# A change to a kernel

A Trainium2 kernel in Tile. Each change is traced through the code before it is run; then its result is given, and at the end why.

## The inputs

From the reference program:

~~~python
D_MODEL = 1024
BATCH = 1
SEQ = 512
DEPTH = 2
GRID_W = 64
CTX_LEN = 256
EPS = 1e-6
N_MOD = 6
HEAD_DIM = 64
N_Q_HEADS = D_MODEL // 128
N_KV_HEADS = N_Q_HEADS // 4
Q_GROUP = N_Q_HEADS // N_KV_HEADS
Q_W = N_Q_HEADS * HEAD_DIM
KV_W = N_KV_HEADS * HEAD_DIM
Q_BLOCK = 128
ROPE_THETA = 10000.0
ROPE_AXIS_DIM = HEAD_DIM // 2
ROPE_FREQS = ROPE_AXIS_DIM // 2
GMLP_CHUNK = 128
GMLP_GROUPS = 4
GMLP_WIDTH = D_MODEL // 2
GMLP_GROUP_W = GMLP_WIDTH // GMLP_GROUPS
GLA_HEADS = 4
GLA_QK_W = D_MODEL // 4
GLA_V_W = D_MODEL // 2
GLA_DK = GLA_QK_W // GLA_HEADS
GLA_DV = GLA_V_W // GLA_HEADS
GLA_RANK = 16
GLA_TAU = 16.0
GLA_CHUNK = 64
FFN_HIDDEN = 128 * ((8 * D_MODEL // 3 + 127) // 128)
CONV_WIDTH = 3
IN_SPLITS = (GMLP_WIDTH, GMLP_WIDTH, Q_W, KV_W, KV_W, GLA_QK_W, GLA_QK_W, GLA_V_W, GLA_RANK, GLA_RANK, GLA_V_W, D_MODEL, D_MODEL, D_MODEL)
IN_WIDTH = sum(IN_SPLITS)
kernel_name = "hybrid_gated_branch_diffusion_block"
~~~

The reference program's inputs, by name, type and shape:

~~~text
x: float32 [1, 512, 1024]
c: float32 [1, 1024]
ctx: float32 [1, 256, 1024]
c_ctx: float32 [1024]
w_ada: float32 [2, 1024, 6144]
b_ada: float32 [2, 6144]
norm1_g: float32 [2, 1024]
norm2_g: float32 [2, 1024]
w_in: float32 [2, 1024, 6432]
q_norm_g: float32 [2, 64]
k_norm_g: float32 [2, 64]
gmlp_norm_g: float32 [2, 512]
w_spatial: float32 [2, 4, 128, 128]
b_spatial: float32 [2, 4, 128]
w_alpha2: float32 [2, 2, 16, 256]
b_alpha: float32 [2, 2, 256]
gla_norm_g: float32 [2, 512]
w_br_a: float32 [2, 512, 1024]
w_br_b: float32 [2, 512, 1024]
w_br_c: float32 [2, 512, 1024]
w_out: float32 [2, 1024, 1024]
w_ffn_up: float32 [2, 1024, 5632]
conv_w: float32 [2, 3, 5632]
conv_b: float32 [2, 5632]
w_ffn_down: float32 [2, 2816, 1024]
final_norm_g: float32 [1024]
~~~

## The kernel

This version passes the check below.

~~~python
import math
from contextlib import ExitStack
import numpy as np
import concourse.bass as bass
import concourse.tile as tile
from concourse import mybir
from concourse._compat import with_exitstack
F32 = mybir.dt.float32
F32R = mybir.dt.float32r
I32 = mybir.dt.int32
AF = mybir.ActivationFunctionType
ALU = mybir.AluOpType
PSUM = bass.MemoryType.PSUM
P = 128
D = 1024
KT = 8
TX = 512
TC = 256
TA = TX + TC
EPS = 1e-6
HID = 2816
NH = HID // P
GELU_C = 0.7978845608028654
GELU_A = 0.044715
RS2 = 0.7071067811865476
SWAP = [(i + 16) % 32 for i in range(32)]
C_N1, C_N2, C_BADA, C_QG, C_QGP, C_KG, C_KGP, C_GMG, C_BAL, C_GLG, C_CW, C_CB = (
    0, 8, 16, 64, 65, 66, 67, 68, 72, 76, 80, 80 + 132)
C_LAYER = 80 + 132 + 44
C_FNG = 2 * C_LAYER
C_EPS = C_FNG + 8
C_EPS4 = C_EPS + 1
NCV = C_EPS + 2
FB_W = (416, 512, 256)
@with_exitstack
def hybrid_kernel(ctx: ExitStack, tc: tile.TileContext, A: dict, out: bass.AP):
    nc = tc.nc
    V, S, G, TE = nc.vector, nc.scalar, nc.gpsimd, nc.tensor
    cnt = [0]
    ph = ["init"]
    pace = [None, None]
    def opened(name, bufs=1, **kw):
        cm = tc.tile_pool(name=name, bufs=bufs, **kw)
        return cm, cm.__enter__()
    def close(cm):
        cm.__exit__(None, None, None)
    def T(pl, shape, tag, dt=F32, bufs=None):
        cnt[0] += 1
        return pl.tile(shape, dt, tag=tag, name=f"{ph[0]}__{tag}_{cnt[0]}", **({} if bufs is None else {"bufs": bufs}))
    cp = ctx.enter_context(tc.tile_pool(name="const", bufs=1))
    wp = ctx.enter_context(tc.tile_pool(name="w", bufs=1))
    tp = ctx.enter_context(tc.tile_pool(name="tmp", bufs=1))
    hp = ctx.enter_context(tc.tile_pool(name="h", bufs=1))
    def tmp(w=TA, dt=F32):
        return T(tp, [P, w], "t", dt, bufs=4)
    def ftmp(w=TA, dt=F32):
        return T(tp, [P, w], "f", dt, bufs=2)
    ident = T(cp, [P, P], "ident")
    G.dma_start(out=ident, in_=A["ident"])
    cv = T(cp, [P, NCV], "cv")
    G.dma_start(out=cv, in_=A["cvec"])
    ones = T(cp, [P, 3, P], "ones")
    G.dma_start(out=ones, in_=A["ones"])
    mods = [T(cp, [P, 48, 2], f"mods{l}") for l in range(2)]
    amod = T(cp, [P, 8, 2], "amod")
    def wload(src, n=D):
        raw = T(wp, [P, D], "wr", bufs=4)
        nc.sync.dma_start(out=raw[:, :n], in_=src)
        return raw
    def ada_load(pl, src, nb):
        w = T(pl, [P, D], "wa", bufs=nb)
        nc.sync.dma_start(out=w, in_=src)
        return w
    def ada_tile(pl, cond, l, j, nb=2):
        w = ada_load(pl, A["w_ada"][l, j], nb)
        for i in range(2):
            junk = T(pl, [P, D], "junk", dt=mybir.dt.bfloat16, bufs=1)
            V.scalar_tensor_tensor(junk, w, 1.0, cond[:, i, :], ALU.mult, ALU.mult, accum_out=mods[l][:, j, i:i + 1])
    def ada(pl, cond, l, chunks, nb=2):
        for ch in chunks:
            for kt in range(KT):
                old, ph[0] = ph[0], f"ada{l}"
                with tc.issue_after(pace[0].ins):
                    ada_tile(pl, cond, l, ch * 8 + kt, nb)
                    if kt == KT - 1:
                        ada_bias(l, ch)
                ph[0] = old
                yield
    def first_mod(psf, k):
        raw = ada_load(condp, A["w_ada0"][k], 6)
        ps = T(psf, [P, 512], "fb")
        for q in range(KT):
            TE.matmul(out=ps[0:2, 0:P], lhsT=condT[:, 0, q, :], rhs=raw[:, q * P:(q + 1) * P],
                      start=(q == 0), stop=(q == KT - 1))
        b = C_BADA
        m = mods[0]
        with ExitStack() if k == 0 else tc.issue_after(pace[0].ins):
            ada_tile(condp, cond, 0, 8 + k, 6)
        S.activation(m[:, 8 + k, :], m[:, 8 + k, :], AF.Identity, bias=cv[:, b + 8 + k:b + 9 + k])
        V.scalar_tensor_tensor(amod[:, k, :], m[:, 8 + k, :], 1.0, cv[:, C_N1 + k:C_N1 + k + 1].to_broadcast([P, 2]),
                               ALU.add, ALU.mult)
        shr = T(xin, [2, P], "shr", bufs=2)
        S.copy(out=shr, in_=ps[0:2, 0:P])
        yield
        TE.transpose(ps[:, 256:258], shr, ident[0:2, 0:2])
        S.activation(m[:, k, :], ps[:, 256:258], AF.Identity, bias=cv[:, b + k:b + k + 1])
        yield
    def ada_bias(l, ch):
        c0 = l * C_LAYER + C_BADA + ch * 8
        m = mods[l][:, ch * 8:ch * 8 + 8, :]
        V.tensor_tensor(out=m, in0=m, in1=cv[:, c0:c0 + 8].unsqueeze(2).to_broadcast([P, 8, 2]), op=ALU.add)
    def drain(gen, n=None):
        while n is None or n > 0:
            if next(gen, "end") == "end":
                return
            if n is not None:
                n -= 1
    def ranges(W):
        return [(0, 0, TX)] if W == TX else [(0, 0, TX), (1, TX, TA)]
    def colmm(ps, lhsT, rhs, W):
        for _, a, b in ranges(W):
            TE.matmul(out=ps[:, a:b], lhsT=lhsT, rhs=rhs[:, a:b], start=True, stop=True)
    def rstd_of(ps, n):
        y0 = tmp()
        S.activation(y0[:, :n], ps, AF.Abs_reciprocal_sqrt, bias=cv[:, C_EPS:C_EPS + 1])
        y2 = tmp()
        S.activation(y2[:, :n], y0[:, :n], AF.Square, scale=RS2)
        V.scalar_tensor_tensor(y2[:, :n], ps, EPS, y2[:, :n], ALU.add, ALU.mult)
        V.scalar_tensor_tensor(y0[:, :n], y2[:, :n], 1.5, y0[:, :n], ALU.subtract, ALU.mult, reverse0=True)
        return y0
    def acc_sq(ss, first, x):
        n = x.shape[-1]
        if first:
            S.activation(ss[:, :n], x, AF.Square)
        else:
            sq = tmp()
            S.activation(sq[:, :n], x, AF.Square)
            V.tensor_tensor(out=ss[:, :n], in0=ss[:, :n], in1=sq[:, :n], op=ALU.add)
    def norm_r(ss, n, psb, tag):
        ps = T(psb, [P, 512], tag)
        TE.matmul(out=ps[:, :n], lhsT=ones[:, 0, :], rhs=ss[:, :n], start=True, stop=True)
        return rstd_of(ps[:, :n], n)
    def htiles():
        return ([T(hp, [P, TA], "hh", F32R, bufs=8) for _ in range(KT)],
                [T(hp, [P, TA], "hl", F32R, bufs=8) for _ in range(KT)])
    def set_amod(l, gcol, scale_ch):
        c = l * C_LAYER + gcol
        V.scalar_tensor_tensor(amod, mods[l][:, scale_ch * 8:scale_ch * 8 + 8, :], 1.0,
                               cv[:, c:c + 8].unsqueeze(2).to_broadcast([P, 8, 2]), ALU.add, ALU.mult)
    def h_tile(l, x, k, rg, r, shift_ch, h):
        i, a, b = rg
        n = b - a
        t = tmp()
        sh = mods[l][:, shift_ch * 8 + k, i:i + 1]
        hi, lo = h[0][k][:, a:b], h[1][k][:, a:b]
        V.scalar_tensor_tensor(t[:, :n], x[:, a:b], amod[:, k, i:i + 1], r[:, :n], ALU.mult, ALU.mult)
        S.activation(hi, t[:, :n], AF.Identity, bias=sh)
        return V.scalar_tensor_tensor(lo, t[:, :n], sh, hi.bitcast(F32), ALU.add, ALU.subtract)
    def split(hi, lo, src):
        S.copy(out=hi, in_=src)
        return V.tensor_tensor(out=lo, in0=src, in1=hi.bitcast(F32), op=ALU.subtract)
    def wsplit(raw, n):
        wh = T(wp, [P, 512], "wh", F32R, bufs=4)
        wl = T(wp, [P, 512], "wl", F32R, bufs=4)
        pace[1] = split(wh[:, :n], wl[:, :n], raw)
        return wh, wl
    def wsplits(raw, K, keep=None):
        if keep is not None:
            hi, lo = [T(*keep[:3], F32R, bufs=keep[3])[:, :K * P] for _ in range(2)]
            cuts = [(a, min(a + 512, K * P)) for a in range(0, K * P, 512)]
            for a, b in cuts:
                split(hi[:, a:b], lo[:, a:b], raw[:, a:b])
            return [(hi[:, a:b], lo[:, a:b]) for a, b in cuts]
        return [wsplit(raw[:, k0 * P:min(k0 + 4, K) * P], min(4, K - k0) * P) for k0 in range(0, K, 4)]
    def mm3(ps, w, k, K, hi, lo, rg):
        c = (k % 4) * P
        a_h, a_l = w[k // 4][0][:, c:c + P], w[k // 4][1][:, c:c + P]
        f, e = (k == 0), (k == K - 1)
        for _, a, b in rg:
            TE.matmul(out=ps[:, a:b], lhsT=a_h, rhs=hi[k][:, a:b], start=f, stop=False)
            TE.matmul(out=ps[:, a:b], lhsT=a_h, rhs=lo[k][:, a:b], start=False, stop=False)
        for _, a, b in rg:
            TE.matmul(out=ps[:, a:b], lhsT=a_l, rhs=hi[k][:, a:b], start=False, stop=e)
    def mtile_g(psb, raw, K, hi, lo, rg):
        ps = T(psb, [P, 1024], "big")
        if isinstance(rg, int):
            rg = ranges(rg)
        w = wsplits(raw, K)
        for k in range(K):
            mm3(ps, w, k, K, hi, lo, rg)
            if k % 2 == 1 and k < K - 1:
                yield
        return ps
    def mtile(*a):
        g = mtile_g(*a)
        while True:
            try:
                next(g)
            except StopIteration as e:
                return e.value
    def gelu2(dst, ps, t):
        S.activation(t, ps, AF.Square)
        V.scalar_tensor_tensor(t, t, 1.0 / GELU_A, ps, ALU.add, ALU.mult)
        S.activation(t, t, AF.Tanh, scale=GELU_C * GELU_A)
        V.scalar_tensor_tensor(dst, t, 1.0, ps, ALU.add, ALU.mult)
    spill, xsp = A["spill"], A["xsp"]
    ph[0] = "start"
    cond_cm, condp = opened("cond0")
    x_cm, xin = opened("xin")
    condT = T(xin, [P, 2, KT, 2], "condT")
    nc.sync.dma_start(out=condT[:, 0], in_=A["condT"])
    xres = []
    for k in range(KT):
        t = T(xin, [P, TA], "xin", bufs=8)
        nc.sync.dma_start(out=t, in_=A["xc"][:, k, :])
        xres.append(t)
    S.activation(condT[:, 1], condT[:, 0], AF.Tanh, scale=0.5)
    warm = T(xin, [P, 2], "warm")
    S.activation(warm, condT[:, 1, 0, :], AF.Abs_reciprocal_sqrt)
    V.scalar_tensor_tensor(condT[:, 0], condT[:, 1], 1.0, condT[:, 0], ALU.add, ALU.mult)
    V.tensor_scalar(out=condT[:, 0], in0=condT[:, 0], scalar1=0.5, scalar2=None, op0=ALU.mult)
    h = htiles()
    psf_cm, psf = opened("psf0", bufs=8, space=PSUM)
    ss = T(xin, [P, TA], "ss")
    for k in range(KT):
        acc_sq(ss, k == 0, xres[k])
    cond = T(condp, [P, 2, D], "cond")
    onef = T(xin, [P, P], "onef")
    G.memset(onef, 1.0)
    for i in range(2):
        for q0 in (0, 4):
            pc = T(psf, [P, 512], "fb")
            for q in range(q0, q0 + 4):
                dg = T(xin, [P, P], "dg", bufs=8)
                V.tensor_scalar(out=dg, in0=ident, scalar1=condT[:, 0, q, i:i + 1], scalar2=None, op0=ALU.mult)
                TE.matmul(out=pc[:, (q - q0) * P:(q - q0 + 1) * P], lhsT=onef, rhs=dg, start=True, stop=True)
            S.copy(out=cond[:, i, q0 * P:(q0 + 4) * P], in_=pc)
    rr = []
    for l in range(2):
        W = TA if l == 0 else TX
        ntx = 6 if l == 0 else 4
        lc = l * C_LAYER
        hh, hl = h
        ph[0] = f"L{l}fb"
        def h_next(k, rg):
            return h_tile(l, xres[k], k, rg, rr[rg[0]], 0, h)
        vs_cm, vsp = opened("vst%d" % l, side="right")
        vst = [T(vsp, [P, 256], "vst", F32R, bufs=6) for _ in range(6)]
        qgs = T(vsp, [P, 2], "qgs")
        gv_cm, gvp = opened("gv%d" % l, side="right")
        gv = [T(gvp, [P, 512], "gv", bufs=6) for _ in range(6)]
        atok = [T(gvp, [P, 32], "atok", bufs=6) for _ in range(6)]
        al_cm, alp = opened("al%d" % l, side="right")
        wsp = T(alp, [P, 4, P], "wsp")
        bsp = T(alp, [P, 4, P], "bsp")
        v2 = [T(alp, [P, 512], "v2", bufs=6) for _ in range(ntx)]
        ssv = T(alp, [P, 24], "ssv")
        def v_part(tok):
            t = tmp()
            gelu2(v2[tok], v2[tok], t[:, :512])
            for g in range(4):
                j = ftmp()
                S.activation(j[:, :P], v2[tok][:, g * P:(g + 1) * P], AF.Square,
                             accum_out=ssv[:, tok * 4 + g:tok * 4 + g + 1])
        if l == 1:
            psf_cm, psf = opened("psf1", bufs=8, space=PSUM)
        order = (0, 1, 2) if l == 0 else (1, 0, 2)
        for gi in order:
            n = FB_W[gi]
            toks = range(ntx if gi == 1 else 6)
            begin = gi == order[0]
            if begin and l == 0:
                ada0 = ada(condp, cond, 0, (2,), 6)
                fm = [first_mod(psf, k) for k in range(KT)]
                rr = [norm_r(ss[:, a:b], b - a, psf, "fb") for i, a, b in ranges(TA)]
                next(fm[0])
                next(fm[0])
            if gi == 2:
                for tk in toks:
                    a, b = tk * P, (tk + 1) * P
                    ps = T(psf, [P, 512], "fb")[:, :n]
                    for k in range(KT):
                        wh, wl = [w_[:, (k % 2) * n:(k % 2 + 1) * n] for w_ in w[k // 2]]
                        TE.matmul(out=ps, lhsT=hh[k][:, a:b], rhs=wh, start=(k == 0), stop=False)
                        TE.matmul(out=ps, lhsT=hh[k][:, a:b], rhs=wl, start=False, stop=False)
                        TE.matmul(out=ps, lhsT=hl[k][:, a:b], rhs=wh, start=False, stop=(k == 7))
                    if tk % 2:
                        S.copy(out=gv[tk][:, 256:512], in_=ps)
                    else:
                        V.tensor_copy(out=gv[tk][:, 256:512], in_=ps)
                continue
            pss = [T(psf, [P, 512], "fb")[:, :n] for _ in toks]
            for k in range(KT):
                if k % 2 == 0:
                    raw = wload(A["w_fb%d" % gi][l, :, k * n:(k + 2) * n], 2 * n)
                wh, wl = wsplit(raw[:, (k % 2) * n:(k % 2 + 1) * n], n)
                if begin and l == 0:
                    for rg in ranges(W):
                        pace[0] = h_next(k, rg)
                    for k_ in ((1, 2, 1) if k == 0 else (k + 2, k + 1)):
                        if k_ < KT:
                            next(fm[k_])
                elif gi == 0 and l == 1:
                    h_next(k, (1, TX, TA))
                if begin and l == 1 and k == 4:
                    rr.append(norm_r(sss[1], TC, psf, "fb"))
                for tk in toks:
                    a, b = tk * P, (tk + 1) * P
                    TE.matmul(out=pss[tk], lhsT=hh[k][:, a:b], rhs=wh[:, :n], start=(k == 0), stop=False)
                    TE.matmul(out=pss[tk], lhsT=hh[k][:, a:b], rhs=wl[:, :n], start=False, stop=False)
                    TE.matmul(out=pss[tk], lhsT=hl[k][:, a:b], rhs=wh[:, :n], start=False, stop=(k == 7))
                pace[0] = pace[1]
                if l == 0 and gi == 1:
                    drain(ada0, 1)
                if l == 1 and k % 2 == 0:
                    drain(ada1, 1)
            if begin:
                with tc.issue_after(pace[1].ins):
                    V.tensor_scalar(out=qgs, in0=cv[:, lc + C_QG:lc + C_QG + 2], scalar1=0.125, scalar2=None,
                                    op0=ALU.mult)
                nc.sync.dma_start(out=wsp, in_=A["wsp"][l])
                nc.sync.dma_start(out=bsp, in_=A["bsp"][l])
                if l == 0:
                    nc.sync.dma_start(out=A["csp"], in_=cond[0:1])
            if gi == 0:
                close(x_cm)
            if order.index(gi) == 1:
                w = []
                for k in range(0, KT, 4):
                    w += wsplits(wload(A["w_fb2"][l, :, k * FB_W[2]:(k + 4) * FB_W[2]]), KT)
            for tk in toks:
                ps = pss[tk]
                if gi == 0:
                    S.copy(out=atok[tk], in_=ps[:, 128:160])
                    v4 = vst[tk].rearrange("p (a b) -> p a b", b=64)
                    src = ps[:, 0:128].rearrange("p (a b) -> p a b", b=64)
                    split(v4[:, 0:4:3, :], v4[:, 1:3, :], src)
                    V.tensor_copy(out=gv[tk][:, 0:256], in_=ps[:, 160:416])
                elif tk % 2:
                    S.copy(out=v2[tk], in_=ps)
                else:
                    V.tensor_copy(out=v2[tk], in_=ps)
        for tk in range(ntx):
            v_part(tk)
        close(psf_cm)
        if l == 0:
            close(cond_cm)
        psb_cm, psb = opened("psb%d" % l, bufs=3, space=PSUM)
        psm_cm, psm = opened("psm%d" % l, bufs=2, space=PSUM)
        yp_cm, yp = opened("y%d" % l)
        def ytile():
            return T(yp, [P, W], "y", F32R, bufs=12), T(yp, [P, W], "y", F32R, bufs=12)
        ph[0] = f"L{l}gla"
        yc_h, yc_l = [], []
        gla_cm, gp = opened("gla%d" % l)
        a1T = T(gp, [32, TA], "a1T")
        w2 = T(gp, [32, 4, P], "w2")
        G.dma_start(out=w2, in_=A["w2"][l])
        amask = T(gp, [P, 2, P], "amask", I32)
        G.dma_start(out=amask, in_=A["amask"])
        smask = T(gp, [P, TA], "smask", mybir.dt.bfloat16)
        G.memset(smask, 1.0)
        G.memset(smask[:, ::64], 0.0)
        at = T(psb, [P, 1024], "big")
        for tk in range(6):
            TE.transpose(at[0:32, tk * P:(tk + 1) * P], atok[tk], ident)
        S.copy(out=a1T, in_=at[0:32, :TA])
        def gla_decay(pair):
            ep, em, dcs = [], [], []
            for hd in (2 * pair, 2 * pair + 1):
                pz = T(psb, [P, 1024], "big")
                colmm(pz, w2[:, hd, :], a1T, TA)
                ba = cv[:, lc + C_BAL + hd:lc + C_BAL + hd + 1]
                e_ = T(gp, [P, TA], "E+", bufs=3)
                z_ = T(gp, [P, TA], "E-", bufs=3)
                S.activation(e_, pz[:, :TA], AF.Abs, bias=ba)
                V.tensor_scalar(out=z_, in0=pz[:, :TA], scalar1=ba, scalar2=0.0, op0=ALU.add, op1=ALU.min)
                S.activation(e_, e_, AF.Exp, scale=-1.0)
                ep.append(e_)
                em.append(z_)
            for z_, e_ in zip(em, ep):
                S.activation(e_, e_, AF.Ln, bias=1.0)
            for z_, e_ in zip(em, ep):
                V.tensor_tensor(out=z_, in0=z_, in1=e_, op=ALU.subtract)
                V.tensor_tensor_scan(z_[0:64], smask[0:64], z_[0:64], 0.0, ALU.mult, ALU.add)
                V.tensor_tensor_scan(z_[64:128, ::-1], smask[64:128], z_[64:128, ::-1], 0.0, ALU.mult, ALU.add)
                S.activation(e_, z_, AF.Exp, scale=1.0 / 16)
                S.activation(z_, z_, AF.Exp, scale=-1.0 / 16)
                dec = T(gp, [P, 12], "dec", bufs=4)
                e3 = e_.rearrange("p (c j) -> p c j", j=64)
                V.tensor_copy(out=dec[0:64], in_=e3[0:64, :, 63])
                V.tensor_copy(out=dec[64:128], in_=e3[64:128, :, 0])
                dcs.append(dec)
            return ep, em, dcs
        first = gla_decay(0)
        ph[0] = f"L{l}gmlp"
        rv = T(alp, [P, 24], "rv")
        rw = T(alp, [P, 24], "rw")
        n4 = ntx * 4
        V.tensor_scalar(out=ssv[:, :n4], in0=ssv[:, :n4], scalar1=1.0 / P, scalar2=4 * EPS, op0=ALU.mult, op1=ALU.add)
        S.activation(rv[:, :n4], ssv[:, :n4], AF.Abs_reciprocal_sqrt)
        S.activation(rw[:, :n4], rv[:, :n4], AF.Square, scale=RS2)
        V.tensor_tensor(out=rw[:, :n4], in0=rw[:, :n4], in1=ssv[:, :n4], op=ALU.mult)
        V.scalar_tensor_tensor(rv[:, :n4], rw[:, :n4], 1.5, rv[:, :n4], ALU.subtract, ALU.mult, reverse0=True)
        for tk in range(ntx):
            V.tensor_tensor(out=v2[tk].rearrange("p (g c) -> p g c", c=P), in0=v2[tk].rearrange("p (g c) -> p g c", c=P),
                            in1=rv[:, tk * 4:tk * 4 + 4].unsqueeze(2).to_broadcast([P, 4, P]), op=ALU.mult)
        ya_h, ya_l = [], []
        def gmlp_u(g):
            pu = mtile(psb, wload(A["w_u"][l, g]), KT, hh, hl, W)
            u2 = tmp()
            t = tmp()
            gelu2(u2[:, :W], pu[:, :W], t[:, :W])
            return u2
        def gmlp_f(g, u2):
            pf = T(psb, [P, 1024], "big")
            for tk in range(ntx):
                TE.matmul(out=pf[:, tk * P:(tk + 1) * P], lhsT=v2[tk][:, g * P:(g + 1) * P], rhs=wsp[:, g, :],
                          start=True, stop=True)
            f = ftmp()
            V.scalar_tensor_tensor(f[:, :W].rearrange("p (n i) -> p n i", i=P), pf[:, :W].rearrange("p (n i) -> p n i", i=P),
                                   cv[:, lc + C_GMG + g:lc + C_GMG + g + 1],
                                   bsp[:, g, :].unsqueeze(1).to_broadcast([P, ntx, P]), ALU.mult, ALU.add)
            V.scalar_tensor_tensor(f[:, :W], f[:, :W], 0.5, u2[:, :W], ALU.mult, ALU.mult)
            hi, lo = ytile()
            split(hi, lo, f[:, :W])
            ya_h.append(hi)
            ya_l.append(lo)
        prev = None
        for g in range(4):
            u2 = gmlp_u(g)
            if prev is not None:
                gmlp_f(g - 1, prev)
            prev = u2
        gmlp_f(3, prev)
        close(al_cm)
        def merge(name, step, gate, yh, yl, mo):
            for m in range(8):
                old, ph[0] = ph[0], f"L{l}{name}"
                pg = yield from mtile_g(psb, wload(A["w_g"][l, gate * 8 + m]), KT, hh, hl, W)
                ph[0] = f"L{l}{name}"
                th = ftmp()
                S.activation(th[:, :W], pg[:, :W], AF.Tanh, scale=0.5)
                ph[0] = old
                yield
                old, ph[0] = ph[0], f"L{l}{name}"
                if m % 2 == 0:
                    raw = wload(A["w_br"][l, gate * 4 + m // 2])
                if len(mo) > 3:
                    drain(*mo[3])
                py = mtile(psb, raw[:, (m % 2) * 512:(m % 2 + 1) * 512], 4, yh, yl, W)
                pace[0] = V.scalar_tensor_tensor(th[:, :W], th[:, :W], 1.0, py[:, :W], ALU.add, ALU.mult)
                if step > 0:
                    pv = T(mo[0], [P, W], "pv", bufs=1)
                    nc.sync.dma_start(out=pv[:, :W], in_=spill[m, :, :W])
                    V.tensor_tensor(out=th[:, :W], in0=th[:, :W], in1=pv[:, :W], op=ALU.add)
                if step < 2:
                    nc.sync.dma_start(out=spill[m, :, :W], in_=th[:, :W])
                else:
                    hi = T(mo[0], [P, W], "m", F32R, bufs=16)
                    lo = T(mo[0], [P, W], "m", F32R, bufs=16)
                    S.activation(hi, th[:, :W], AF.Identity, scale=0.5)
                    V.scalar_tensor_tensor(lo, th[:, :W], 0.5, hi.bitcast(F32), ALU.mult, ALU.subtract)
                    mo[1].append(hi)
                    mo[2].append(lo)
                ph[0] = old
                yield
        fill = merge("mga", 0, 0, ya_h, ya_l, () if l == 0 else (None, None, None, (ada1, 1)))
        ph[0] = f"L{l}gla"
        gb_cm, gb = opened("glb%d" % l, side="right")
        zb = []
        for i in range(2):
            z = T(gb, [P, 4, P], f"zb{i}")
            G.memset(z, 0.0)
            zb.append(z)
        def gla_pair(pair, dk):
            ep, em, dcs = dk
            pq = mtile(psb, wload(A["w_gq"][l, pair]), KT, hh, hl, W)
            qin, kin = ep, em
            for i in range(2):
                for d in range(2):
                    q_ = ep[i][d * 64:d * 64 + 64, :W]
                    V.scalar_tensor_tensor(q_, pq[i * 64:i * 64 + 64, :W], 0.125, q_, ALU.mult, ALU.mult)
            pk = mtile(psb, wload(A["w_gk"][l, pair]), KT, hh, hl, TA)
            kst = []
            for i in range(2):
                for d in range(2):
                    k_ = em[i][d * 64:d * 64 + 64]
                    V.tensor_tensor(out=k_, in0=pk[i * 64:i * 64 + 64, :TA], in1=k_, op=ALU.mult)
                ks = tmp()
                V.tensor_tensor(out=ks.rearrange("p (c j) -> p c j", j=64),
                                in0=kin[i].rearrange("p (c j) -> p c j", j=64),
                                in1=dcs[i].unsqueeze(2).to_broadcast([P, 12, 64]), op=ALU.mult)
                kst.append(ks)
            yield
            kt_, sl, am_ = [], [], [[], []]
            def attend(i):
                for t0, t1 in ((0, 4), (4, 6))[:len(ranges(W))]:
                    n_ = t1 - t0
                    for d in range(2):
                        pa = T(psm, [P, 512], "sm")
                        for tk in range(t0, t1):
                            a, b = tk * P, (tk + 1) * P
                            TE.matmul(out=pa[:, (tk - t0) * P:(tk - t0 + 1) * P],
                                      lhsT=kin[i][d * 64:d * 64 + 64, a:b], rhs=qin[i][d * 64:d * 64 + 64, a:b],
                                      start=True, stop=True)
                        V.copy_predicated(zb[d][:, :n_, :], amask[:, d, :].unsqueeze(1).to_broadcast([P, n_, P]),
                                          pa[:, :n_ * P].rearrange("p (t i) -> p t i", i=P))
                    am = T(gb, [P, n_, P], f"am{t0}", bufs=2)
                    V.tensor_tensor(out=am, in0=zb[0][:, :n_, :], in1=zb[1][:, :n_, :], op=ALU.add)
                    am_[i] += [am[:, j, :] for j in range(n_)]
            for i in range(2):
                pt = T(psb, [P, 1024], "big")
                for tk in range(6):
                    TE.transpose(pt[:, tk * P:(tk + 1) * P], kst[i][:, tk * P:(tk + 1) * P], ident)
                ktok = T(gb, [P, TA], "ktok", bufs=2)
                S.copy(out=ktok, in_=pt[:, :TA])
                kt_.append(ktok)
                sall = T(gb, [P, 12, P], "sall", bufs=2)
                G.memset(sall[0:64, 8, :], 0.0)
                G.memset(sall[64:128, 11, :], 0.0)
                sl.append(sall)
            attend(0)
            yield
            def useg(i, cs_):
                ho = (2 * pair + i) * P
                pu = []
                for par in range(2):
                    pb = T(psm, [P, 512], "sm")
                    for n_, c in enumerate(cs_[par::2]):
                        TE.matmul(out=pb[:, n_ * P:(n_ + 1) * P],
                                  lhsT=kt_[i][par * 64:par * 64 + 64, (c // 2) * P:(c // 2 + 1) * P],
                                  rhs=gv[c // 2][par * 64:par * 64 + 64, ho:ho + P], start=True, stop=True)
                    pu.append(pb)
                return pu
            def step(i, pu, c0, r0, c, cn):
                n_ = (c - c0) // 2
                V.scalar_tensor_tensor(sl[i][r0:r0 + 64, cn, :], sl[i][r0:r0 + 64, c, :], dcs[i][r0:r0 + 64, c:c + 1],
                                       pu[c % 2][r0:r0 + 64, n_ * P:(n_ + 1) * P], ALU.mult, ALU.add)
            def ctx_states(i):
                pu = useg(i, [8, 9, 10, 11])
                for c, cn, c_, cn_ in ((8, 9, 11, 10), (9, 10, 10, 9), (10, 11, 9, 8), (11, 0, 8, 7)):
                    step(i, pu, 8, 0, c, cn)
                    step(i, pu, 8, 64, c_, cn_)
            def x_states(i):
                pu = useg(i, list(range(8)))
                for j in range(7):
                    step(i, pu, 0, 0, j, j + 1)
                    step(i, pu, 0, 64, 7 - j, 6 - j)
            def outp(i):
                hd = 2 * pair + i
                ho = hd * P
                po = T(psb, [P, 1024], "big")
                for tk in range(ntx):
                    TE.matmul(out=po[:, tk * P:(tk + 1) * P], lhsT=gv[tk][:, ho:ho + P], rhs=am_[i][tk],
                              start=True, stop=False)
                    for cc in range(2):
                        c = 2 * tk + cc
                        TE.matmul(out=po[:, c * 64:c * 64 + 64], lhsT=sl[i][:, c, :],
                                  rhs=qin[i][:, c * 64:c * 64 + 64], start=False, stop=(cc == 1))
                sq = tmp()
                S.activation(sq[:, :W], po[:, :W], AF.Square)
                o_s = qin[i]
                V.tensor_scalar(out=o_s[:, :W], in0=po[:, :W], scalar1=cv[:, lc + C_GLG + hd:lc + C_GLG + hd + 1],
                                scalar2=None, op0=ALU.mult)
                return sq
            def onorm(i, sq):
                p2 = T(psb, [P, 1024], "big")
                colmm(p2, ones[:, 2, :], sq, W)
                r = rstd_of(p2[:, :W], W)
                V.tensor_tensor(out=qin[i][:, :W], in0=qin[i][:, :W], in1=r[:, :W], op=ALU.mult)
            def ogate(i):
                hd = 2 * pair + i
                pr = mtile(psb, wload(A["w_r"][l, hd]), KT, hh, hl, W)
                o_s, th = qin[i], kin[i]
                S.activation(th[:, :W], pr[:, :W], AF.Tanh, scale=0.5)
                V.scalar_tensor_tensor(th[:, :W], th[:, :W], 1.0, pr[:, :W], ALU.add, ALU.mult)
                V.scalar_tensor_tensor(o_s[:, :W], o_s[:, :W], 0.5, th[:, :W], ALU.mult, ALU.mult)
                hi, lo = ytile()
                split(hi, lo, o_s[:, :W])
                yc_h.append(hi)
                yc_l.append(lo)
            ctx_states(0)
            yield
            attend(1)
            x_states(0)
            yield
            ctx_states(1)
            yield
            sq0 = outp(0)
            x_states(1)
            yield
            sq1 = outp(1)
            onorm(0, sq0)
            yield
            onorm(1, sq1)
            ogate(0)
            ogate(1)
        for pair in range(2):
            dk = first if pair == 0 else gla_decay(1)
            if pair == 1:
                drain(fill, 3)
            for _ in gla_pair(pair, dk):
                drain(fill, 3)
        drain(fill)
        close(gla_cm)
        close(gb_cm)
        close(gv_cm)
        ph[0] = f"L{l}att"
        yb_h, yb_l = [], []
        att_cm, ap = opened("att%d" % l)
        pre_cm, pp = opened("attp%d" % l)
        cs = T(pp, [P, 2, TX], "cs")
        nc.sync.dma_start(out=cs, in_=A["cs"])
        def qk_rope(ps, W_, g, gp_):
            sq = tmp()
            S.activation(sq[:, :W_], ps[:, :W_], AF.Square)
            sh = tmp()
            V.stream_shuffle(sh[:, :TX], ps[:, :TX], SWAP)
            qn = T(pp, [P, TA], "qn", bufs=2)
            V.scalar_tensor_tensor(qn[:, :TX], ps[:, :TX], g, cs[:, 0, :], ALU.mult, ALU.mult)
            if W_ > TX:
                V.tensor_scalar(out=qn[:, TX:W_], in0=ps[:, TX:W_], scalar1=g, scalar2=None, op0=ALU.mult)
            V.scalar_tensor_tensor(sh[:, :TX], sh[:, :TX], gp_, cs[:, 1, :], ALU.mult, ALU.mult)
            V.tensor_tensor(out=qn[:, :TX], in0=qn[:, :TX], in1=sh[:, :TX], op=ALU.add)
            return qn, sq
        def qk_norm(qn, sq, W_):
            p2 = T(psb, [P, 1024], "big")
            colmm(p2, ones[:, 1, :], sq, W_)
            r = rstd_of(p2[:, :W_], W_)
            V.tensor_tensor(out=qn[:, :W_], in0=qn[:, :W_], in1=r[:, :W_], op=ALU.mult)
        khh = [T(ap, [P, TA], f"khh{i}", F32R) for i in range(2)]
        kl = T(ap, [P, TA], "kl", F32R)
        qst = {}
        def kstack(kn):
            for i in range(2):
                kk, r = khh[i], slice(i * 64, i * 64 + 64)
                for d in range(2):
                    S.copy(out=kk[d * 64:d * 64 + 64], in_=kn[r])
                V.tensor_tensor(out=kl[r], in0=kn[r], in1=kk[r].bitcast(F32), op=ALU.subtract)
        def qstack(t, qn):
            for i in range(2):
                qs = T(ap, [P, W], "qs", F32R, bufs=8)
                r0, r1 = i * 64, 64 - i * 64
                S.copy(out=qs[r0:r0 + 64], in_=qn[r0:r0 + 64, :W])
                V.tensor_tensor(out=qs[r1:r1 + 64], in0=qn[r0:r0 + 64, :W], in1=qs[r0:r0 + 64].bitcast(F32),
                                op=ALU.subtract)
                qst[t, i] = qs
        fill = merge("mgc", 1, 2, yc_h, yc_l, (ap,))
        pend = None
        for t in range(-1, 4):
            if t < 0:
                ps = mtile(psb, wload(A["w_k"][l]), KT, hh, hl, TA)
                now = qk_rope(ps, TA, cv[:, lc + C_KG:lc + C_KG + 1], cv[:, lc + C_KGP:lc + C_KGP + 1])
            else:
                ps = mtile(psb, wload(A["w_q"][l, t]), KT, hh, hl, W)
                now = qk_rope(ps, W, qgs[:, 0:1], qgs[:, 1:2])
            if pend is not None:
                qk_norm(pend[0], pend[1], TA if t == 0 else W)
                if t == 0:
                    kstack(pend[0])
                else:
                    qstack(t - 1, pend[0])
            pend = now
        drain(fill, 4)
        qk_norm(pend[0], pend[1], W)
        qstack(3, pend[0])
        close(pre_cm)
        drain(fill, 4)
        run_cm, rp = opened("attr%d" % l)
        units = [(t, i, qt) for t in range(4) for i in range(2) for qt in range(ntx)]
        ys, prs, pts = {}, {}, {}
        def keys(qt):
            return [(0, TX), (TX, TA)] if qt < 4 else [(TX, TA)]
        def scores(u):
            t, i, qt = u
            r0, q0 = i * 64, qt * P
            kr = keys(qt)
            c0 = kr[0][0]
            qs = qst[t, i]
            ps = T(psb, [P, 1024], "big")
            for a, b in kr:
                TE.matmul(out=ps[:, a:b], lhsT=qs[:, q0:q0 + P], rhs=khh[i][:, a:b], start=True, stop=False)
                TE.matmul(out=ps[:, a:b], lhsT=qs[r0:r0 + 64, q0:q0 + P], rhs=kl[r0:r0 + 64, a:b], start=False, stop=True)
            st = T(rp, [P, 4], "st", bufs=4)
            V.reduce_max(out=st[:, 0:1], in_=ps[:, c0:TA], axis=mybir.AxisListType.X, negate=True)
            pr = T(rp, [P, TA], "pr", bufs=2)
            S.activation(pr[:, c0:TA], ps[:, c0:TA], AF.Exp, bias=st[:, 0:1], accum_out=st[:, 1:2])
            V.reciprocal(out=st[:, 2:3], in_=st[:, 1:2])
            V.tensor_scalar(out=pr[:, c0:TA], in0=pr[:, c0:TA], scalar1=st[:, 2:3], scalar2=None, op0=ALU.mult)
            prs[u] = pr
        def turn(u):
            t, i, qt = u
            k0, qq = keys(qt)[0][0] // P, qt % 2
            if qq == 0:
                pts[t, i, qt // 2] = (T(rp, [P, 6, 256], "pt", F32R, bufs=4), T(rp, [P, 6, 256], "pt", F32R, bufs=4))
            pth, ptl = pts[t, i, qt // 2]
            pr = prs.pop(u)
            for ka in range(k0, 6, 3) if k0 == 0 else (k0,):
                kb = min(ka + 3, 6)
                pt = T(psm, [P, 512], "sm")
                for kt in range(ka, kb):
                    TE.transpose(pt[:, (kt - ka) * P:(kt - ka + 1) * P], pr[:, kt * P:(kt + 1) * P], ident)
                src = pt[:, :(kb - ka) * P].rearrange("p (k q) -> p k q", q=P)
                split(pth[:, ka:kb, qq * P:(qq + 1) * P], ptl[:, ka:kb, qq * P:(qq + 1) * P], src)
        def weigh(u):
            t, i, qt = u
            qh = qt // 2
            k0 = keys(qt)[0][0] // P
            r0, r1 = i * 64, 64 - i * 64
            pth, ptl = pts.pop((t, i, qh))
            pv = T(psm, [P, 512], "sm")
            for kt in range(k0, 6):
                vv = vst[kt][:, i * P:(i + 1) * P]
                TE.matmul(out=pv[:, :256], lhsT=vv, rhs=pth[:, kt, :], start=(kt == k0), stop=False)
                TE.matmul(out=pv[:, :256], lhsT=vv, rhs=ptl[:, kt, :], start=False, stop=(kt == 5))
            if t not in ys:
                ys[t] = T(rp, [P, W], "yraw", bufs=1)
            y = ys[t]
            yo = T(rp, [P, 256], "yo", bufs=1)
            S.copy(out=yo[r0:r0 + 64], in_=pv[r1:r1 + 64, :256])
            V.tensor_tensor(out=y[r0:r0 + 64, qh * 256:qh * 256 + 256], in0=pv[r0:r0 + 64, :256],
                            in1=yo[r0:r0 + 64], op=ALU.add)
            if i == 1 and qt == ntx - 1:
                hi, lo = ytile()
                split(hi, lo, y)
                yb_h.append(hi)
                yb_l.append(lo)
        nu = len(units)
        due = 2.0
        mo = []
        fill_b = merge("mgb", 2, 1, yb_h, yb_l, mo)
        for s in range(nu + 4):
            if s < nu:
                scores(units[s])
            if 0 <= s - 2 < nu:
                turn(units[s - 2])
            if s < nu:
                due += 34 / nu
                while due >= 1.0:
                    if next(fill, "end") == "end":
                        drain(fill_b, 1)
                    due -= 1.0
            if 0 <= s - 4 < nu and units[s - 4][2] % 2 == 1:
                weigh(units[s - 4])
        drain(fill)
        close(run_cm)
        close(att_cm)
        close(vs_cm)
        if l == 0:
            cond_cm, condp = opened("cond1", side="right")
            cond = T(condp, [P, 2, D], "cond")
            nc.sync.dma_start(out=cond, in_=A["csp"][0].partition_broadcast(P))
            ada0 = ada(condp, cond, 0, (4, 3, 5))
            ada1 = ada(condp, cond, 1, (1, 0, 2, 4, 3, 5))
        ph[0] = f"L{l}mgb"
        mp_cm, mp = opened("m%d" % l, side="right")
        mh, ml = [], []
        mo += [mp, mh, ml, (ada0, 2) if l == 0 else (ada1, 1)]
        drain(fill_b)
        close(yp_cm)
        ph[0] = f"L{l}wo"
        x_cm, xpool = opened("x%d" % l)
        xm = [T(xpool, [P, W], "x", bufs=8) for _ in range(KT)]
        rgs = ranges(TA) if l == 0 else [(0, 0, 256), (0, 256, 512)]
        set_amod(l, C_N2, 4)
        h = htiles()
        def resid(m, ps, rg, gate_ch, x0):
            i, a, b = rg
            pace[0] = V.scalar_tensor_tensor(xm[m][:, a:b], ps[:, a:b], mods[l][:, gate_ch * 8 + m, i:i + 1], x0, ALU.mult, ALU.add)
        rr = []
        def two_parts(src, K, ah, al, done, ll, shift_ch, keep, nkeep, late):
            sss = [T(xpool, [P, TX], "ss", bufs=2) for _ in rgs]
            kept = {}
            extra = list(range(2, 2 + nkeep))
            second = [7, 6] + [m for m in range(6) if m not in extra] + extra
            for n_, rg in enumerate(rgs):
                for x_, m in enumerate(range(KT) if n_ == 0 else second):
                    if m in kept:
                        w, ps = kept.pop(m)
                    else:
                        w, ps = wsplits(wload(src(m), K * P), K, keep if n_ == 0 and m in extra else None), None
                    k0 = 0
                    if ps is not None:
                        k0 = K - 1
                    else:
                        ps = T(psb, [P, 1024], "big")
                    if late and n_ == 0 and m == 0:
                        w1, ps1 = wsplits(wload(src(1), K * P), K), T(psb, [P, 1024], "big")
                        for w_, p_ in ((w, ps), (w1, ps1)):
                            for k in range(K - 1):
                                mm3(p_, w_, k, K, ah, al, [rg])
                        kept[1] = w1, ps1
                        k0 = K - 1
                    for k in range(k0, K):
                        mm3(ps, w, k, K, ah, al, [rg])
                    if n_ == 0 and (m >= 6 or m in extra):
                        kept[m] = w, None
                    done(n_, rg, m, ps)
                    acc_sq(sss[n_], x_ == 0, xm[m][:, rg[1]:rg[2]])
                    if n_ == 1 and x_ == 1:
                        rr[:] = [norm_r(sss[0], rgs[0][2] - rgs[0][1], psm, "sm")]
                    if n_ == 1 and x_ >= 4:
                        for k in (2 * x_ - 8, 2 * x_ - 7):
                            if ll is None:
                                final(rgs[0], rr[0], k)
                            else:
                                h_tile(ll, xm[k], k, rgs[0], rr[0], shift_ch, h)
            return sss[1]
        def wo_done(n_, rg, m, ps):
            _, a, b = rg
            x0 = ftmp()
            nc.sync.dma_start(out=x0[:, a:b], in_=A["xc"][:, m, a:b] if l == 0 else xsp[m, :, a:b])
            resid(m, ps, rg, 2, x0[:, a:b])
        nk = 2 if l == 0 else 4
        kp_cm, kpl = opened("wk%d" % l)
        ss1 = two_parts(lambda m: A["w_o"][l, m], KT, mh, ml, wo_done, l, 3, (kpl, [P, D], "wk", 2 * nk), nk, False)
        close(kp_cm)
        close(mp_cm)
        ph[0] = f"L{l}ffn"
        ff_cm, fp = opened("ffn%d" % l, side="right")
        acts = {}
        def up_half(j, half, pu=None):
            jj = half * NH + j
            if pu is None:
                pu = mtile(psb, wload(A["w_up"][l, jj]), KT, h[0], h[1], W)
            ac = T(fp, [P, W], "ac", bufs=4)
            cwt = [cv[:, lc + C_CW + tap * 44 + jj:lc + C_CW + tap * 44 + jj + 1] for tap in range(3)]
            S.activation(ac, pu[:, :W], AF.Identity, bias=cv[:, lc + C_CB + jj:lc + C_CB + jj + 1], scale=cwt[1])
            for _, a, b in ranges(W):
                V.scalar_tensor_tensor(ac[:, a + 1:b], pu[:, a:b - 1], cwt[0], ac[:, a + 1:b], ALU.mult, ALU.add)
                pace[0] = V.scalar_tensor_tensor(ac[:, a:b - 1], pu[:, a + 1:b], cwt[2], ac[:, a:b - 1], ALU.mult, ALU.add)
            return ac
        def up(j):
            pus = [None, None]
            if j == 0:
                pus = [T(psb, [P, 1024], "big") for _ in range(2)]
                ws = [wsplits(wload(A["w_up"][l, half * NH]), KT) for half in range(2)]
                for n_, rg in enumerate(rgs):
                    for k in range(KT):
                        for i in range(2):
                            mm3(pus[i], ws[i], k, KT, h[0], h[1], [rg])
                        if n_ == 0 and k == 3:
                            rr.append(norm_r(ss1, rgs[1][2] - rgs[1][1], psm, "sm"))
                            for k_ in range(KT):
                                h_tile(l, xm[k_], k_, rgs[1], rr[1], 3, h)
            g_ = up_half(j, 0, pus[0])
            v_ = up_half(j, 1, pus[1])
            th = ftmp()
            S.activation(th[:, :W], g_, AF.Tanh, scale=0.5)
            V.scalar_tensor_tensor(th[:, :W], th[:, :W], 1.0, g_, ALU.add, ALU.mult)
            V.scalar_tensor_tensor(th[:, :W], th[:, :W], 0.5, v_, ALU.mult, ALU.mult)
            hi = T(fp, [P, W], "act", F32R, bufs=18)
            lo = T(fp, [P, W], "act", F32R, bufs=18)
            split(hi, lo, th[:, :W])
            acts[j] = (hi, lo)
            drain(ada0 if l == 0 else ada1, 1)
        groups = [(0, 8), (8, 16), (16, 22)]
        for gi, (g0, g1) in enumerate(groups):
            for j in range(g0, g1):
                if j not in acts:
                    up(j)
            if g1 < NH:
                up(g1)
            ah = [acts[j][0] for j in range(g0, g1)]
            al = [acts[j][1] for j in range(g0, g1)]
            last = g1 == NH
            if last and l == 0:
                h = htiles()
                set_amod(1, C_N1, 1)
            def final(rg, r, k):
                _, a, b = rg
                x_ = xm[k][:, a:b]
                V.scalar_tensor_tensor(x_, x_, cv[:, C_FNG + k:C_FNG + k + 1], r[:, :b - a], ALU.mult, ALU.mult)
                nc.sync.dma_start(out=out[:, k, a:b], in_=x_)
            def down_done(n_, rg, m, ps):
                resid(m, ps, rg, 5, xm[m][:, rg[1]:rg[2]])
                if l == 0 and n_ == 0:
                    nc.sync.dma_start(out=xsp[m], in_=xm[m][:, :TX])
            if last:
                ss1 = two_parts(lambda m: A["w_dn"][l, m, :, g0 * P:g1 * P], g1 - g0, ah, al, down_done,
                                1 if l == 0 else None, 0,
                                (fp, [P, TA], "act", 18) if l == 0 else (fp, [P, TA], "wk", 8), 3 if l == 0 else 4, True)
                continue
            for m in range(KT):
                raw = wload(A["w_dn"][l, m, :, g0 * P:g1 * P], (g1 - g0) * P)
                ps = mtile(psb, raw, g1 - g0, ah, al, W)
                for rg in ranges(W):
                    resid(m, ps, rg, 5, xm[m][:, rg[1]:rg[2]])
                if l == 0:
                    drain(ada1, 1)
        if l == 0:
            sss = [None, ss1]
            xres = xm
        else:
            rr.append(norm_r(ss1, 256, psm, "sm"))
            for k in range(KT):
                final(rgs[1], rr[1], k)
        close(ff_cm)
        if l == 1:
            close(cond_cm)
            close(x_cm)
        close(psm_cm)
        close(psb_cm)
def _mt(w):
    L, K, M = w.shape
    return np.ascontiguousarray(
        w.reshape(L, K // P, P, M // P, P).transpose(0, 3, 2, 1, 4).reshape(L, M // P, P, K))
def _pc(v):
    return v.reshape(-1, P).T
def _layout(I):
    I = {k: np.asarray(v) for k, v in I.items()}
    L = 2
    f32 = np.float32
    A = {}
    xc = np.concatenate([I["x"][0], I["ctx"][0]], axis=0)
    A["xc"] = np.ascontiguousarray(xc.T.reshape(KT, P, TA).transpose(1, 0, 2))
    wa = I["w_ada"]
    A["w_ada0"] = _mt(wa[:1, :, :D])[0]
    cT = np.stack([I["c"].reshape(D), I["c_ctx"].reshape(D)], axis=1)
    A["condT"] = np.ascontiguousarray(cT.reshape(KT, P, 2).transpose(1, 0, 2))
    A["w_ada"] = np.ascontiguousarray(wa.transpose(0, 2, 1).reshape(L, 48, P, D))
    w = I["w_in"]
    o = np.cumsum([0, 512, 512, 512, 128, 128, 256, 256, 512, 16, 16, 512, 1024, 1024, 1024])
    u, v, q, k, vv, gq, gk, gv, af, ab, r, ga, gb, gc = [w[:, :, o[i]:o[i + 1]] for i in range(14)]
    groups = [np.concatenate([vv, af, ab, gv[:, :, :256]], axis=2), v, gv[:, :, 256:]]
    for i, g in enumerate(groups):
        n = g.shape[2]
        A["w_fb%d" % i] = np.ascontiguousarray(g.reshape(L, KT, P, n).transpose(0, 2, 1, 3).reshape(L, P, KT * n))
    A["w_u"], A["w_k"], A["w_gq"], A["w_gk"], A["w_r"] = _mt(u), _mt(k)[:, 0], _mt(gq), _mt(gk), _mt(r)
    A["w_k"] = np.ascontiguousarray(A["w_k"])
    perm = np.concatenate([np.concatenate([np.arange(t * 64, t * 64 + 64), np.arange((t + 4) * 64, (t + 4) * 64 + 64)])
                           for t in range(4)])
    A["w_q"] = _mt(q[:, :, perm])
    A["w_g"] = np.concatenate([_mt(ga), _mt(gb), _mt(gc)], axis=1)
    br = []
    for name in ("w_br_a", "w_br_b", "w_br_c"):
        b = I[name]
        if name == "w_br_b":
            b = b[:, perm, :]
        t = _mt(b)
        br.append(t.reshape(L, 4, 2, P, 512).transpose(0, 1, 3, 2, 4).reshape(L, 4, P, 1024))
    A["w_br"] = np.ascontiguousarray(np.concatenate(br, axis=1))
    A["w_o"], A["w_up"], A["w_dn"] = _mt(I["w_out"]), _mt(I["w_ffn_up"]), _mt(I["w_ffn_down"])
    A["wsp"] = np.ascontiguousarray(I["w_spatial"].transpose(0, 3, 1, 2))
    A["bsp"] = np.ascontiguousarray(np.broadcast_to(I["b_spatial"][:, None], (L, P, 4, P)))
    w2 = np.zeros((L, 32, 4, P), f32)
    a2 = I["w_alpha2"].reshape(L, 2, 16, 4, 64)
    w2[:, 0:16, :, 0:64] = a2[:, 0]
    w2[:, 16:32, :, 64:128] = a2[:, 1]
    A["w2"] = w2
    cols = []
    sw = np.arange(64).reshape(2, 2, 16)[:, ::-1].reshape(64)
    for l in range(L):
        cols += [_pc(I["norm1_g"][l]), _pc(I["norm2_g"][l]), _pc(I["b_ada"][l])]
        for n in ("q_norm_g", "k_norm_g"):
            g = I[n][l]
            cols += [np.tile(g, 2)[:, None], np.tile(g[sw], 2)[:, None]]
        cols.append(_pc(I["gmlp_norm_g"][l]))
        ba = I["b_alpha"][l].reshape(2, 4, 64)
        cols.append(np.concatenate([ba[0].T, ba[1].T], axis=0))
        cols.append(_pc(I["gla_norm_g"][l]))
        for t in range(3):
            cols.append(_pc(I["conv_w"][l, t]))
        cols.append(_pc(I["conv_b"][l]))
    cols.append(_pc(I["final_norm_g"]))
    cols += [np.full((P, 1), EPS, f32), np.full((P, 1), 4 * EPS, f32)]
    A["cvec"] = np.ascontiguousarray(np.concatenate(cols, axis=1).astype(f32, copy=False))
    A["ident"] = np.eye(P, dtype=f32)
    bd = np.zeros((P, P), f32)
    bd[:64, :64] = 1.0 / 64
    bd[64:, 64:] = 1.0 / 64
    A["ones"] = np.ascontiguousarray(np.stack([np.full((P, P), 1.0 / D, f32), bd, np.full((P, P), 1.0 / P, f32)], axis=1))
    t = np.arange(TX)
    inv = (f32(10000.0) ** (-np.arange(16, dtype=f32) / f32(16))).astype(f32)
    d = np.arange(64)
    pos = np.where((d < 32)[:, None], (t // 64)[None], (t % 64)[None]).astype(f32)
    ang = (pos * inv[d % 16][:, None]).astype(f32)
    sgn = np.where(d % 32 < 16, f32(-1), f32(1))[:, None]
    A["cs"] = np.ascontiguousarray(np.stack([np.tile(np.cos(ang), (2, 1)), np.tile(np.sin(ang) * sgn, (2, 1))],
                                            axis=1).astype(f32))
    j = np.arange(P)[:, None]
    i = np.arange(P)[None]
    same = (j // 64) == (i // 64)
    A["amask"] = np.ascontiguousarray(np.stack([same & (j <= i), same & (j >= i)], axis=1).astype(np.int32))
    return A
def kernel(**inputs):
    import concourse.bacc as _bacc
    from concourse.bass_utils import run_bass_kernel_spmd as _run
    arrays = _layout(inputs)
    nc = _bacc.Bacc("TRN2", target_bir_lowering=False, num_devices=1, dynamic_dma_scratch_size=4096)
    A = {}
    for n, a in arrays.items():
        A[n] = nc.dram_tensor(n, a.shape, mybir.dt.from_np(a.dtype), kind="ExternalInput").ap()
    A["spill"] = nc.dram_tensor("spill", (KT, P, TA), F32, kind="Internal").ap()
    A["csp"] = nc.dram_tensor("csp", (1, 2, D), F32, kind="Internal").ap()
    A["xsp"] = nc.dram_tensor("xsp", (KT, P, TX), F32, kind="Internal").ap()
    o = nc.dram_tensor("outT", (P, KT, TX), F32, kind="ExternalOutput").ap()
    with tile.TileContext(nc) as tc:
        with tc.manual_schedule(engines={mybir.EngineType.PE}):
            hybrid_kernel(tc, A, o)
    r = _run(nc, [arrays], core_ids=[0])
    y = r.results[0]["outT"]
    return np.ascontiguousarray(y.transpose(2, 1, 0).reshape(1, TX, D))
~~~

## The check

Each version is built for the chip and then run in the instruction-level simulator with its race detector on. The run must end, and the outputs must be finite and agree with the reference within bounds. A version can fail by a data race, a semaphore race, a deadlock, NaN or inf, wrong values, a read of memory that it has not written, or a refusal by the build. The simulator fills memory that was never written with NaN and refuses most reads of bytes that still belong to an earlier tile. Tile gives a tile its slot at its first write; tiles of one tag take their slots in the order in which the code first writes them, while other ready work may be reordered; a deadlock over slots is found when the kernel is built.

## Change 1, to the kernel above

~~~diff
--- before.py
+++ after.py
@@ -188,7 +188,7 @@
         w = wsplits(raw, K)
         for k in range(K):
             mm3(ps, w, k, K, hi, lo, rg)
-            if k % 2 == 1 and k < K - 1:
+            if k < K - 1:
                 yield
         return ps
     def mtile(*a):
@@ -448,7 +448,7 @@
                     raw = wload(A["w_br"][l, gate * 4 + m // 2])
                 if len(mo) > 3:
                     drain(*mo[3])
-                py = mtile(psb, raw[:, (m % 2) * 512:(m % 2 + 1) * 512], 4, yh, yl, W)
+                py = yield from mtile_g(psb, raw[:, (m % 2) * 512:(m % 2 + 1) * 512], 4, yh, yl, W)
                 pace[0] = V.scalar_tensor_tensor(th[:, :W], th[:, :W], 1.0, py[:, :W], ALU.add, ALU.mult)
                 if step > 0:
                     pv = T(mo[0], [P, W], "pv", bufs=1)
@@ -599,9 +599,9 @@
         for pair in range(2):
             dk = first if pair == 0 else gla_decay(1)
             if pair == 1:
-                drain(fill, 3)
+                drain(fill, 7)
             for _ in gla_pair(pair, dk):
-                drain(fill, 3)
+                drain(fill, 7)
         drain(fill)
         close(gla_cm)
         close(gb_cm)
@@ -662,11 +662,11 @@
                 else:
                     qstack(t - 1, pend[0])
             pend = now
-        drain(fill, 4)
+        drain(fill, 9)
         qk_norm(pend[0], pend[1], W)
         qstack(3, pend[0])
         close(pre_cm)
-        drain(fill, 4)
+        drain(fill, 9)
         run_cm, rp = opened("attr%d" % l)
         units = [(t, i, qt) for t in range(4) for i in range(2) for qt in range(ntx)]
         ys, prs, pts = {}, {}, {}
@@ -697,6 +697,8 @@
             pth, ptl = pts[t, i, qt // 2]
             pr = prs.pop(u)
             for ka in range(k0, 6, 3) if k0 == 0 else (k0,):
+                if ka == 3:
+                    more()
                 kb = min(ka + 3, 6)
                 pt = T(psm, [P, 512], "sm")
                 for kt in range(ka, kb):
@@ -727,22 +729,26 @@
                 yb_h.append(hi)
                 yb_l.append(lo)
         nu = len(units)
-        due = 2.0
+        due = [4.0]
         mo = []
         fill_b = merge("mgb", 2, 1, yb_h, yb_l, mo)
+        def more():
+            if due[0] >= 1.0:
+                if next(fill, "end") == "end":
+                    drain(fill_b, 1)
+                due[0] -= 1.0
         for s in range(nu + 4):
             if s < nu:
                 scores(units[s])
+                due[0] += 84.0 / nu
             if 0 <= s - 2 < nu:
                 turn(units[s - 2])
-            if s < nu:
-                due += 34 / nu
-                while due >= 1.0:
-                    if next(fill, "end") == "end":
-                        drain(fill_b, 1)
-                    due -= 1.0
+            more()
             if 0 <= s - 4 < nu and units[s - 4][2] % 2 == 1:
                 weigh(units[s - 4])
+                more()
+            while due[0] >= 2.0:
+                more()
         drain(fill)
         close(run_cm)
         close(att_cm)
~~~

### Trace

1. Hunks.
 - `mtile_g` now yields after every k except the last. For K=8 that is 7 yields instead of 3; it holds one "big" PSUM tile and its "wh"/"wl" tiles across them.
 - `merge` turns the py product into `yield from mtile_g(...)`, K=4, so 3 new yields with py and `th` (tag "f") held.
 - The gla drains go from 3 to 7, and the two drains before the attention loop from 4 to 9.
 - `turn` calls `more()` before its second "sm" tile.
 - The loop credit becomes `due = [4.0]` plus `84.0 / nu` per unit, spent by `more()`.

2. Yields per m of `merge`. Old: 3 + 1 (after Tanh) + 1 = 5, total 40. New: 7 + 1 + 3 + 1 = 12, total 96. In gla, `gla_pair` yields 7 times. New calls before pair 1's `ogate`: 49 + 7 + 49 = 105, above 96, so mga is complete there. That matters because tag "y" has 12 slots: ya takes 8, pair 0's yc takes 4, and pair 1's yc needs ya freed. The PE is manually ordered and all ya matmuls precede it. This closes.

3. PSUM. "big" has 3 slots of 2 banks and "sm" has 2 of 1 bank, 8 banks in all. Does the suspended py add a second held "big"? `S.activation(th[:, :W], pg[:, :W], AF.Tanh...)` is pg's last read and stands before py is made, so fill holds one tile at a time. The other code needs at most two more. In `turn`, `more()` sits between two "sm" tiles and merge takes none of that tag. No other tile's group shares a bank with fill's, since live tiles have their own banks, so a suspended accumulation keeps its written bits.

4. SBUF slots. py at K=4 holds one "wh" and one "wl" of 4; pg holds two, as before. raw is read by `wsplits` before the first yield. `th` is one of 2 "f" slots, and nothing in gla or attention other than merge calls `ftmp`. No slot cycle follows.

5. yb against yc in attention, l=0, nu=48. yc (8) plus yb of t=0,1 (4) fill 12 slots; t=2's yb is sure of its slots once mgc is finished. t=3's first `weigh` is unit 37 at s=41 and its second is unit 39 at s=43. Each may hold an "sm" slot while `yraw` waits, so the PE would block at s=44. mgc's last matmul is call 96. By the end of s=42 the granted calls are 18 + 4 + 43·1.75 = 97.25, and less than 2 are left unspent, so at least 96 have run. For l=1 (nu=32), by the end of s=30 the grant is 22 + 31·2.625 = 103.4, and t=3's second weigh is at s=31. No deadlock.

6. How far does fill_b get while `mo` is still `[]`? Old: 8 + 36 = 44 calls, 40 of them yields of fill, so 4 calls reach fill_b: 3 in pg, and the fourth stops after Tanh of m=0. New: 18 + 88 = 106 calls; 1.75 and 2.625 are exact and the tail trips spend the remainder. 96 go to fill, leaving 10 for fill_b. Does this index `mo[0]` while empty? Calls 1–7 are in pg, 8 is after Tanh, and 9 and 10 are inside py after k=0 and k=1. `T(mo[0], ...)` comes only after an 11th yield, at call 12. No IndexError.

7. Call 9 does pass another line, though: `if len(mo) > 3: drain(*mo[3])`. It is evaluated with `mo == []`, so m=0's drain is skipped. In the old version m=0 was parked before that line, and it resumed after `mo += [mp, mh, ml, (ada0, 2) ...]`, so all 8 drains ran.

8. What do these drains produce? For l=0, `ada0 = ada(condp, cond, 0, (4, 3, 5))`, one tile per step. Old: 8·2 = 16 steps, which is chunk 4 and all of chunk 3, with `ada_bias(l, 3)` at its last kt. New: 7·2 = 14 steps: chunk 4 plus kt 0..5 of chunk 3. Columns 30 and 31 of `mods[0]` are not written, and the bias of chunk 3 is not added.

9. Does anything advance ada0 before chunk 3 is read? After `drain(fill_b)` come `set_amod(l, C_N2, 4)` (chunk 4, complete) and `two_parts(..., wo_done, l, 3, ...)`. `wo_done` and `resid` drain nothing; gate chunk 2 was done in fb. The next `drain(ada0 ...)` is at the end of `up(0)`. Inside two_parts, n_=1, x_=4 calls `h_tile` for k=0,1; x_=7 calls it for k=6,7. It reads `sh = mods[l][:, shift_ch * 8 + k, i:i + 1]`, columns 24..31. For k=0..5 the shift lacks its bias. For k=6 and 7 the bytes have no earlier writer: `mods` is in the bufs=1 const pool and is only filled by ada and first_mod. A later write in `up` cannot serve an earlier-traced read; it is ordered after it.

10. Consequence. The simulator filled those columns with NaN, so `S.activation(hi, t, AF.Identity, bias=sh)` writes NaN for h tiles 6 and 7, and the ffn matmuls contract over them into every output. Layer 1 has the same gap: `(ada1, 1)` gives 7 steps rather than 8, so column 31 and chunk 3's bias are missing.

11. Weighing. The build shows no slot cycle and no space change. The missed drain is certain on every schedule. The never-written columns are in a tile owned by its own allocation, so the read should not be refused as foreign bytes; it should surface as NaN at the ScalarE or VectorE result in layer 0's h tiles. An unwritten-read report is the nearest alternative label; wrong values from the missing bias are masked by the NaN.

Verdict before the run: it produces NaN or inf (chance of passing: 3 in 100).

### Result

The version read memory that it had not written, or went out of bounds.

~~~text
RuntimeError: Attempt to read data for sbuf tensor init__mods0_4_75 (id: 9) accessed memory that's uninitialized
~~~

## Trying a fix

Steps 7 to 9 found this fault. The message's `init__mods0_4_75` is `mods[0]`, whose columns 30 and 31 step 8 leaves unwritten; it names no reader or column. The repair is to run m=0's drain after `mo` is filled, without cutting the credit that step 5 counts on.

~~~diff
--- before.py
+++ after.py
@@ -447,7 +447,7 @@
                 if m % 2 == 0:
                     raw = wload(A["w_br"][l, gate * 4 + m // 2])
+                py = yield from mtile_g(psb, raw[:, (m % 2) * 512:(m % 2 + 1) * 512], 4, yh, yl, W)
                 if len(mo) > 3:
                     drain(*mo[3])
-                py = yield from mtile_g(psb, raw[:, (m % 2) * 512:(m % 2 + 1) * 512], 4, yh, yl, W)
                 pace[0] = V.scalar_tensor_tensor(th[:, :W], th[:, :W], 1.0, py[:, :W], ALU.add, ALU.mult)
                 if step > 0:
~~~

Ten early calls park `fill_b` inside m=0's py, before the moved test. It resumes with `mo` filled, so eight drains give 16 steps of `ada0` in layer 0 and 8 of `ada1` in layer 1, covering chunk 3 and its bias. Slots and matmul order stay as built; within each m that drains them, the ada instructions now come after py's matmuls. The remaining risk is a fault in layer 1 that the first error hid, which looks small. Chance of passing: 90 in 100.

The patched version passed the check.

The pass confirms that m=0's drain now runs once `mo` is filled; the patched version was not run on a chip. The patch cures the fault and keeps every hunk. It gives up only the place of the `ada` steps, which now follow py's matmuls for each m, also in layer 1's mga. Another place to mend is a top-up of `ada0` and `ada1` after `drain(fill_b)`.

## Why change 1 failed

A generator resumes after its last `yield`, so a test that it has already passed is not evaluated again for that `m` when `mo` is filled later. This rule comes from the code. Before the change, at most four early calls reached `fill_b`, which left m=0 parked before the test.

A chip would be harmed too (not run): the code makes the shift take leftover bytes in two columns and lack its bias in all eight.

The trace in hindsight. Steps 6 to 9 decided it, and their counts hold. Step 10 is false: "writes NaN for h tiles 6 and 7"; the simulator stopped at the read of `mods0`. Step 11 and the verdict are false for the same reason: "it should surface as NaN"; the report it called an alternative came first. Step 4 is false: "raw is read by `wsplits` before the first yield"; the second half of a `w_br` tile is read only at the following odd m. The second gap, in layer 1, recounts as 16 + 8 + 8 + 7 = 39 of 40 steps; the patched version does not have it, since m=0's drain now stands after py. The trace missed a third gap, in the gate of layer 0: 14 steps and the 9 of `up(0)` to `up(8)` make 23 of the 24 steps of `ada0`, so the first down group would read column 47 of `mods[0]` unwritten and columns 40 to 46 without their bias. With the patch the count is 16 + 9 = 25, which covers all 24. The simulator had already begun the run, so the build found no deadlock over slots, as steps 2 to 5 argued. What follows the stopped read was not run in the failing version; the patched version, with the same slots and matmul order, passed.

To carry over. When a change alters how many yields a generator has, or how often it is advanced, find the exact line where it is parked when a shared list such as `mo` is filled. Then count the side work, here the `ada` steps, that any test passed too early leaves out before its first reader.
